# A change to a kernel

A Trainium2 kernel in raw Bass. Each change is traced through the code before it is run; then its result is given, and at the end why.

## The inputs

From the reference program:

~~~python
D_MODEL = 1024
BATCH = 1
SEQ = 256
DEPTH = 2
DEC_BATCH = 8
DEC_SEQ = 8
PAST_LEN = 2048
PAGE_SIZE = 128
N_EVEN = (DEPTH + 1) // 2
N_ODD = DEPTH // 2
NORM_EPS = 1e-6
MLA_HEADS = 8
MLA_NOPE = 64
MLA_ROPE = 32
MLA_V = 64
MLA_Q_RANK = 384
MLA_KV_RANK = 256
MLA_LAT = MLA_KV_RANK + MLA_ROPE
MLA_SCALE = (MLA_NOPE + MLA_ROPE) ** -0.5
ROPE_THETA = 10000.0
Q_BLOCK = 128
RWKV_HEADS = 8
RWKV_HEAD = 64
RWKV_DIM = RWKV_HEADS * RWKV_HEAD
RWKV_W_LORA = 64
RWKV_A_LORA = 64
RWKV_G_LORA = 128
RWKV_PROJ = 3 * RWKV_DIM + RWKV_W_LORA + RWKV_A_LORA + RWKV_G_LORA
RWKV_SPLITS = [RWKV_DIM, 2 * RWKV_DIM, 3 * RWKV_DIM, 3 * RWKV_DIM + RWKV_W_LORA, 3 * RWKV_DIM + RWKV_W_LORA + RWKV_A_LORA]
RWKV_LN_EPS = 64e-5
EVEN_IN = MLA_Q_RANK + MLA_LAT + RWKV_PROJ
EVEN_MIX = MLA_HEADS * MLA_V + RWKV_DIM
GLA_HEADS = 4
GLA_DK = 128
GLA_DV = 256
GLA_KDIM = GLA_HEADS * GLA_DK
GLA_VDIM = GLA_HEADS * GLA_DV
GLA_GATE_RANK = 16
GLA_GATE_NORM = 16.0
GLA_CHUNK = 64
D_FF = 2816
~~~

The reference program's inputs, by name, type and shape:

~~~text
x_prompt: float32 [1, 256, 1024]
x_sample: float32 [8, 8, 1024]
cache_mla: float32 [1, 160, 128, 288]
state_rwkv: float32 [1, 8, 8, 64, 64]
state_rwkv_shift: float32 [1, 8, 1792]
state_gla: float32 [1, 8, 4, 128, 256]
page_table: int32 [8, 16]
norm_mix_even: float32 [1, 1024]
norm_ffn_even: float32 [1, 1024]
w_in_even: float32 [1, 1024, 2464]
mla_q_norm: float32 [1, 384]
mla_kv_norm: float32 [1, 256]
mla_w_uq: float32 [1, 384, 768]
mla_w_uk: float32 [1, 256, 8, 64]
mla_w_uv: float32 [1, 256, 8, 64]
rwkv_mu: float32 [1, 1792]
rwkv_w0: float32 [1, 512]
rwkv_w2: float32 [1, 64, 512]
rwkv_a0: float32 [1, 512]
rwkv_a2: float32 [1, 64, 512]
rwkv_g2: float32 [1, 128, 512]
rwkv_k_k: float32 [1, 8, 64]
rwkv_k_a: float32 [1, 8, 64]
rwkv_r_k: float32 [1, 8, 64]
rwkv_ln_g: float32 [1, 8, 64]
rwkv_ln_b: float32 [1, 8, 64]
w_out_even: float32 [1, 1024, 1024]
ffn_w_gu_even: float32 [1, 1024, 5632]
ffn_w_down_even: float32 [1, 2816, 1024]
norm_mix_odd: float32 [1, 1024]
norm_ffn_odd: float32 [1, 1024]
w_in_odd: float32 [1, 1024, 3088]
gla_a2: float32 [1, 16, 512]
gla_ab: float32 [1, 512]
gla_norm: float32 [1, 4, 256]
w_out_odd: float32 [1, 1024, 1024]
moe_router: float32 [1, 1024, 8]
moe_w_gu: float32 [1, 8, 1024, 7168]
moe_w_down: float32 [1, 8, 3584, 1024]
final_norm: float32 [1024]
~~~

## The kernel

This version passes the check below. Parts that the changes do not touch are left out, as marked.

~~~python
from contextlib import ExitStack
import numpy as np
import concourse.bass as bass
from concourse import mybir
F32 = mybir.dt.float32
F32R = mybir.dt.float32r
I32 = mybir.dt.int32
ALU = mybir.AluOpType
ACT = mybir.ActivationFunctionType
AX_X = mybir.AxisListType.X
P = 128
D = 1024
DC = D // P
SEQ, NB, DS = 256, 8, 8
TOK = SEQ + NB * DS
TILES = [(0, P), (P, P), (2 * P, NB * DS)]
PAST, PAGE = 2048, 128
NPAGE = PAST // PAGE
H = 8
NOPE, ROPE, VD = 64, 32, 64
# ... lines 21 to 23 left out
RH, RD = 8, 64
RDIM = RH * RD
RPROJ = 3 * RDIM + 64 + 64 + 128
RT = RPROJ // P
# ... lines 28 to 34 left out
RC, GC = 64, 32
# ... lines 36 to 49 left out
def constants():
# ... lines 51 to 81 left out
    rot = np.zeros((ROPE, ROPE))
# ... lines 83 to 85 left out
    f["rot4"] = np.kron(np.eye(4), rot)
    for name, block in (("krep", np.eye(ROPE)), ("krot", rot)):
# ... lines 88 to 94 stand in the diff
    f["slots"] = np.broadcast_to(j, (P, P))[:, 0:96]
    f["token"] = 4 * (i + P * np.arange(3)[None, :])
    f["part_of"] = i // 32
    e = np.arange(NE)
    f["tie"] = np.broadcast_to((e[None, :] < e[:, None]).reshape(1, 64), (P, 64))
    c = np.arange(24)
# ... lines 101 to 103 left out
    cols, at, parts = {}, 0, []
    for k, a in f.items():
        a = np.ascontiguousarray(a, dtype=np.float32)
        cols[k] = (at, a.shape[1])
# ... lines 108 to 110 left out
class Signal:
    def __init__(self, sem):
        self.sem, self.n = sem, 0
# ... lines 114 to 118 left out
def model(nc, A, O):
# ... lines 120 to 122 left out
    def sem(name):
        names[0] += 1
        layer_sems.append(nc.alloc_semaphore(f"{name}_{names[0]}"))
        return layer_sems[-1]
# ... lines 127 to 131 left out
    def sbuf(scope, name, shape, dt=F32):
        names[0] += 1
        return scope.enter_context(nc.sbuf_tensor(f"{name}_{names[0]}", shape, dt))
    with ctx:
        CC, _ = constants()
        consts = sbuf(ctx, "consts", [P, sum(n for _, n in CC.values())])
        def C(name, rows=P, lo=0, hi=None):
            at, n = CC[name]
            return consts[0:rows, at + lo:at + (n if hi is None else hi)]
# ... lines 141 to 147 left out
        WIDE = [2048, 1536]
# ... lines 149 to 188 left out
        ps = [ctx.enter_context(nc.psum_tensor(f"bank{b}", [P, 512], F32)) for b in range(8)]
        dve_order, act_order, pool_order, stored = (Signal(ctx.enter_context(nc.semaphore(x))) for x in (
            "dve_order", "act_order", "pool_order", "stored"))
        def dv(v, ins):
            done(v, ins, dve_order)
# ... lines 194 to 197 left out
        def store(eng, dst, src):
            eng.dma_start(dst, src).then_inc(stored.sem, 16)
            stored.n += 16
        def load(eng, dst, src, sig):
            eng.dma_start(dst, src).then_inc(sig.sem, 16)
            sig.n += 16
# ... lines 204 to 230 left out
        def rms_steps(name, src, chunks, gain, dst, width, eps=EPS, bank=7, scratch=None):
# ... lines 232 to 256 left out
        def projection(name, w_dram, pieces, outs, src, norm=None):
            NS, NSP, NBK = 4, 3, 8
# ... lines 259 to 332 left out
        with ExitStack() as ev:
# ... lines 334 to 336 left out
            rwT = sbuf(ev, "rwT", [P, RT, TOK])
            with ExitStack() as ml:
# ... lines 339 to 348 left out
                with ExitStack() as st:
                    NS, NSP, NBK = 4, 3, 6
# ... lines 351 to 556 left out
                def turn_in(t, out, pair, e):
                    quad, x, part = turn_entry(e)
                    for n in range(4):
                        page = 4 * quad + n
                        cols = slice(n * P, (n + 1) * P)
# ... lines 562 to 567 left out
                def turn_dst(e):
                    quad, x, part = turn_entry(e)
                    cols = slice(quad * 512, (quad + 1) * 512)
# ... lines 571 to 573 left out
                with ExitStack() as qs:
                    qlT = sbuf(qs, "qlT", [P, 2, H, TOK])
                    qpT = sbuf(qs, "qpT", [P, 2, TOK])
                    with ExitStack() as st:
# ... lines 578 to 597 left out
                        with nc.Block() as block:
# ... lines 599 to 621 left out
                            def _(t):
# ... lines 623 to 660 left out
                                def scores(h):
                                    if h >= 3:
                                        t.wait_ge(p_exp, h - 2)
                                    for q0, k1, at in ((0, P, 0), (P, SEQ, P)):
                                        for c in range(3):
# ... lines 666 to 668 left out
                                            else:
                                                mm = t.matmul(ps[h % 3][:, at:at + k1], qpT[rows, h // 4, q0:q0 + P], kroT[rows, 0:k1], start=False, stop=True,
                                                              tile_position=(ROPE * (h % 4), 0))
# ... lines 672 to 768 left out
                            def _(v):
# ... lines 770 to 788 left out
                                src = ps[7][0:2 * ROPE, :].rearrange("p (h b t) -> p b h t", h=H, b=NB)
# ... lines 790 to 1014 left out
            with ExitStack() as rk:
                bF = sbuf(rk, "bF", [P, 4, TOK])
                kF = sbuf(rk, "kF", [P, 4, TOK])
                gT = sbuf(rk, "gT", [P, 4, TOK])
                bonus = sbuf(rk, "bonus", [P, 4, TOK])
                rowB = sbuf(rk, "rowB", [P, 3, RDIM])
                rowK = sbuf(rk, "rowK", [P, 3, RDIM])
                rowV = sbuf(rk, "rowV", [P, 3, RDIM])
                wend = sbuf(rk, "wend", [P, 4, 4])
                wends = sbuf(rk, "wends", [P, 4, NB])
                S0T = sbuf(rk, "S0T", [P, NB, 4, RD])
                with ExitStack() as st:
# ... lines 1027 to 1030 left out
                    g2 = sbuf(st, "g2", [P, RDIM])
                    lastc = sbuf(st, "last_cols", [P, 1 + NB, RT])
                    lastr = sbuf(st, "last_rows", [(1 + NB) * RT, P])
                    dif = sbuf(st, "dif", [P, RT, TOK])
                    tw = sbuf(st, "tw", [64, TOK])
                    sg = sbuf(st, "sg", [P, TOK])
# ... lines 1037 to 1053 stand in the diff
                            load(sp, shrow[:, :], A["state_rwkv_shift"][0], sh_in)
                            load(sp, lora[0:64, :], A["rwkv_w2"][0], lo_in)
                            load(sp, lora[64:128, :], A["rwkv_a2"][0], lo_in)
                            load(sp, g2[:, :], A["rwkv_g2"][0], lo_in)
                            for b in range(NB):
                                load(sp, srow[:, b, :].rearrange("v (h k) -> v h k", h=RH), A["state_rwkv"][0, b].rearrange("h v k -> v h k"), s_in)
# ... lines 1060 to 1062 left out
                            sp.wait_ge(stored.sem, stored.n)
                        @block.vector
                        def _(v):
                            v.tensor_copy(lastc[:, 0, :], rwT[:, :, SEQ - 1])
                            v.tensor_copy(lastc[:, 1:1 + NB, :], rwT[:, :, SEQ + DS - 1:TOK:DS].rearrange("p c b -> p b c")).then_inc(lc_ready, 1)
# ... lines 1068 to 1092 left out
                            v.wait_ge(kk_full, 1)
                            v.tensor_scalar(rn[:, 0:2, :], ps[4][:, 0:2 * RH].rearrange("p (i h) -> p i h", i=2), 1e-24, None, ALU.max)
                            v.tensor_scalar(rn[0:64, 2, :], ps[4][0:64, 2 * RH:3 * RH], 1e-24, None, ALU.max).then_inc(kk_var, 1)
# ... lines 1096 to 1099 left out
                            v.tensor_tensor(t3, t4, t3, ALU.subtract).then_inc(ex_in, 1)
                            v.wait_ge(kk_root, 1)
                            v.reciprocal(rn[:, 0:2, :], rn[:, 0:2, :])
                            v.reciprocal(rn[0:64, 2, :], rn[0:64, 2, :]).then_inc(rn_ready, 1)
# ... lines 1104 to 1111 left out
                            last.then_inc(bo_ready, 1)
                            for c in range(4):
                                v.wait_ge(bc_full, c + 1)
                                last = v.tensor_tensor(kk[:, c, :], kk[:, c, :], ps[4 + c][:, 0:TOK], ALU.mult)
                            last.then_inc(kk_ready, 1)
                            v.wait_ge(kk_ready, 1)
                            dv(v, v.tensor_tensor(bF[:, :, :], kk, t5, ALU.mult))
                            v.wait_ge(ex_out, 1)
                            for c in range(4):
                                v.tensor_tensor(bF[:, c, :], bF[:, c, :], kF[:, c, :], ALU.mult).then_inc(b_ready, 1)
                            v.wait_ge(b_ready, 4)
                            for c in range(4):
                                v.tensor_tensor(kF[:, c, :], kT[:, c, :], kF[:, c, :], ALU.mult).then_inc(k_ready, 1)
                            v.wait_ge(ex_out, 2)
                            v.scalar_tensor_tensor(out=AR[:, :, 0, :], in0=kk, scalar=-1.0, in1=t3, op0=ALU.mult, op1=ALU.mult)
                            v.wait_ge(ex_out, 3)
# ... lines 1128 to 1141 stand in the diff
                            def shifted(g):
                                for c in GROUPS[g]:
                                    last = s.activation(dif[:, c, 1:TOK], rwT[:, c, 0:TOK - 1], ACT.Copy, scale=V("rwkv_mu", c))
# ... lines 1145 to 1148 left out
                            s.activation(tw[:, :], rwT[0:64, 12, :], ACT.Tanh).then_inc(tg_ready, 1)
                            shifted(2)
                            shifted(3)
                            s.activation(sg[:, :], rwT[:, 13, :], ACT.Sigmoid).then_inc(tg_ready, 1)
                            for n in range(8):
                                s.wait_ge(lo_full, n + 1)
                                c = n % 4
                                dst, bias = (t3, "rwkv_w0") if n < 4 else (t5, "rwkv_a0")
                                s.activation(dst[:, c, :], ps[c][:, 0:TOK], ACT.Sigmoid, bias=V(bias, c)).then_inc(lo_act, 1)
                            s.wait_ge(kk_var, 1)
                            s.activation(rn[:, 0:2, :], rn[:, 0:2, :], ACT.Sqrt)
                            s.activation(rn[0:64, 2, :], rn[0:64, 2, :], ACT.Sqrt).then_inc(kk_root, 1)
# ... lines 1161 to 1166 stand in the diff
                                r = TILES[i][1]
                                s.activation(rx[0:r, i, :, :], rn[0:r, i, :].rearrange("p (h o) -> p h o", o=1).to_broadcast([r, RH, RD]), ACT.Copy).then_inc(rx_ready, 1)
                            s.wait_ge(ex_in, 1)
                            s.activation(kF[:, :, :], t4, ACT.Exp, scale=HALF_E).then_inc(ex_out, 1)
                            s.activation(t3, t3, ACT.Exp, scale=-HALF_E).then_inc(ex_out, 1)
                            s.activation(bonus[:, :, :], t4, ACT.Exp, scale=-HALF_E).then_inc(ex_out, 1)
                            for c in range(4):
                                s.wait_ge(lo_full, 9 + c)
                                s.activation(gT[:, c, :], ps[c][:, 0:TOK], ACT.Copy).then_inc(lo_act, 1)
# ... lines 1176 to 1185 stand in the diff
                            for c in range(RT):
                                mm = t.transpose(ps[0][:, c * NB:(c + 1) * NB], shrow[:, c * P:(c + 1) * P], C("ident", NB, 0, NB))
                            mm.then_inc(sh_full, 1)
                            t.wait_ge(lc_ready, 1)
                            t.transpose(ps[1][0:(1 + NB) * RT, 0:P], lastc[:, :, :].rearrange("p b c -> p (b c)"), C("ident")).then_inc(lr_full, 1)
# ... lines 1191 to 1194 left out
                            mm.then_inc(kk_full, 1)
# ... lines 1196 to 1199 left out
                            for n in range(8):
# ... lines 1201 to 1205 left out
                                else:
                                    mm = t.matmul(ps[c][:, 0:TOK], lora[64:128, c * P:(c + 1) * P], rwT[64:128, 12, :], start=True, stop=True)
                                mm.then_inc(lo_full, 1)
# ... lines 1209 to 1215 stand in the diff
                                t.wait_ge(lo_act, 5 + c)
                                t.matmul(ps[c][:, 0:TOK], g2[:, c * P:(c + 1) * P], sg[:, :], start=True, stop=True).then_inc(lo_full, 1)
                            t.wait_ge(kk_var, 1)
                            t.wait_ge(v_taken, 3)
                            for c in range(4):
                                for i, (lo, r) in enumerate(TILES):
                                    if c == 0:
                                        t.wait_ge(rx_ready, i + 1)
                                    mm = t.transpose(ps[4 + c][:, lo:lo + r], rx[0:r, i, 2 * c:2 * c + 2, :].rearrange("p h d -> p (h d)"), C("ident", r, 0, r))
                                mm.then_inc(bc_full, 1)
                            t.wait_ge(bo_ready, 1)
                            t.wait_ge(kk_ready, 1)
                            for c in range(4):
                                mm = t.matmul(ps[4 + c][:, 0:TOK], C("head_ones"), t2[:, c, :], start=True, stop=True)
                            mm.then_inc(bo_full, 1)
                            t.wait_ge(s_in.sem, 16 * NB)
                            for n in range(NB):
                                if n < 4:
                                    t.wait_ge(lo_act, 9 + n)
                                else:
                                    t.wait_ge(st_free, n - 3)
# ... lines 1237 to 1252 stand in the diff
                XT = sbuf(rk, "XT", [P, 3, RH, RC])
                with ExitStack() as st:
                    X = sbuf(st, "X", [P, 3, RH, RC])
                    T1 = sbuf(st, "T1", [P, 3, RH, RC])
                    b_full, b_ready, k_full, k_ready, xt_ready = (sem(x) for x in ("b_full", "b_ready", "k_full", "k_ready", "xt_ready"))
# ... lines 1258 to 1262 left out
                    with nc.Block() as block:
                        @block.tensor
                        def _(t):
                            def pairs(i, src, banks):
                                lo = TILES[i][0]
                                for pr in range(4):
                                    for par in range(2):
                                        for b in range(BLOCKS[i]):
                                            hs, js = slice(64 * par, 64 * par + 64), slice(lo + RC * b, lo + RC * b + RC)
# ... lines 1272 to 1280 left out
                            for i in range(3):
                                pairs(i, bF, (2 * i, 2 * i + 1)).then_inc(b_full, 1)
                            for li in range(5):
# ... lines 1284 to 1290 left out
                                if li < 3:
                                    if li:
                                        t.wait_ge(k_ready, li)
# ... lines 1294 to 1300 left out
                        def _(v):
# ... lines 1302 to 1310 left out
                            for i, (lo, r) in enumerate(TILES):
                                v.wait_ge(b_full, i + 1)
                                masked(BM, i, (2 * i, 2 * i + 1), b_ready)
                                v.wait_ge(b_ready, i + 1)
# ... lines 1315 to 1336 left out
                with ExitStack() as st:
                    NCH = SEQ // RC
                    ST = sbuf(st, "ST", [P, NCH + 1, 4, RD])
                    AV = sbuf(st, "AV", [P, 2, RH, 2, RD])
                    WU = sbuf(st, "WU", [P, 2, RH, 2, RD])
                    PT = sbuf(st, "PT", [P, NCH, 4, RD])
# ... lines 1343 to 1363 stand in the diff
                        return slice(RC * (c % 2), RC * (c % 2) + RC)
                    def four(bank, at):
# ... lines 1366 to 1368 left out
                    with nc.Block() as block:
                        @block.tensor
                        def _(t):
                            def head(h):
                                return slice(64 * (h % 2), 64 * (h % 2) + 64), h // 2, slice(h * RD, (h + 1) * RD)
                            def transitions(cs):
                                for pr in range(4):
                                    for c in cs:
                                        for h in (2 * pr, 2 * pr + 1):
                                            hs, _, cols = head(h)
# ... lines 1379 to 1383 left out
                            def own_terms(cs):
                                for pr in range(4):
                                    for c in cs:
                                        for h in (2 * pr, 2 * pr + 1):
                                            hs, _, cols = head(h)
# ... lines 1389 to 1396 left out
                            def step(c):
                                t.wait_ge(s_ready, c)
                                for h in range(RH):
                                    hs, pr, _ = head(h)
                                    mm = t.matmul(ps[7][hs, pr * RD:(pr + 1) * RD], PT[hs, c, pr, :], ST[hs, c, pr, :], start=True, stop=True)
                                mm.then_inc(s_full, 1)
                            def from_state(c):
                                for h in range(RH):
                                    hs, pr, _ = head(h)
# ... lines 1406 to 1421 stand in the diff
                                mm.then_inc(a_full, 1)
                                for h in range(RH):
                                    for c in (2 * i, 2 * i + 1):
                                        js, cols = block_of(c), slice(h * RD, (h + 1) * RD)
                                        mm = t.matmul(ps[2 + i][js, cols], KM[js, i, h, 0, :], rowV[js, i, cols], start=True, stop=True)
                                mm.then_inc(r_full, 1)
                            for h in range(RH):
                                hs, pr, _ = head(h)
# ... lines 1430 to 1433 left out
                            mm.then_inc(sy_full, 1)
                            for h in range(RH):
                                mm = t.matmul(ps[7][0:64, h * RD:(h + 1) * RD], KM[0:64, 2, h, 0, :], rowV[0:64, 2, h * RD:(h + 1) * RD], start=True, stop=True)
                            mm.then_inc(mv_full, 1)
                            t.wait_ge(a_ready, 2)
                            for i in range(2):
# ... lines 1440 to 1447 left out
                                if i == 0:
                                    t.wait_ge(sy_ready, 2)
                                    for pr in range(4):
                                        mm = t.transpose(ps[4][0:64, pr * P:(pr + 1) * P], SY[:, pr, 0, :], C("ident"))
                                    mm.then_inc(tr_full, 1)
# ... lines 1453 to 1459 left out
                            t.wait_ge(r2_ready, 1)
                            for h in range(RH):
                                mm = t.matmul(ps[4][0:64, h * RD:(h + 1) * RD], XT[0:64, 2, h, :], rhs2[:, h * RD:(h + 1) * RD], start=True, stop=True)
                            mm.then_inc(u2_full, 1)
# ... lines 1464 to 1469 left out
                            t.wait_ge(u2_ready, 1)
                            for h in range(RH):
                                hs, pr, cols = head(h)
                                out = ps[5][hs, pr * 64:(pr + 1) * 64]
                                t.matmul(out, U2[:, cols], BM[0:64, 2, h, 1, :], start=True, stop=False)
                                mm = t.matmul(out, rowV[0:64, 2, cols], KM[0:64, 2, h, 1, :], start=False, stop=True)
                            mm.then_inc(y2_full, 1)
                            step(2)
# ... lines 1478 to 1497 stand in the diff
                                i = c // 2
                                v.tensor_tensor(PT[:, c, :, :], four(P_BANK[c], 0), C("ident64").rearrange("p (o t) -> p o t", o=1).to_broadcast([P, 4, RD]), ALU.add)
                                return v.tensor_tensor(AR[:, :, 1, chunk(c)], four(P_BANK[c], 256), AR[:, :, 1, chunk(c)], ALU.add)
                            def decayed(c):
                                return wend[:, :, c:c + 1].to_broadcast([P, 4, RD])
                            def advance(c):
                                v.wait_ge(s_full, c)
                                if c % 2:
                                    v.wait_ge(q_act, c // 2 + 1)
                                v.tensor_tensor(ST[:, c + 1, :, :], Q[:, c, :, :], four(7, 0), ALU.add).then_inc(s_sum, 1)
# ... lines 1508 to 1527 stand in the diff
                            v.wait_ge(w_full, 2)
                            v.tensor_copy(WU[:, 0, 4:8, :, :].rearrange("p h a v -> p (h a v)"), ps[1][:, :]).then_inc(wu_dve, 1)
                            v.wait_ge(tr_full, 1)
                            v.tensor_copy(rhs2[:, :], ps[4][0:64, :]).then_inc(rhs_copied, 1)
                            v.wait_ge(w_full, 4)
                            v.tensor_copy(WU[:, 1, 4:8, :, :].rearrange("p h a v -> p (h a v)"), ps[3][:, :]).then_inc(wu_dve, 1)
# ... lines 1534 to 1539 stand in the diff
                            v.wait_ge(p_full, 1)
                            taken(1).then_inc(p_ready, 1)
                            v.wait_ge(p_full, 2)
# ... lines 1543 to 1577 stand in the diff
                                s.wait_ge(a_full, i + 1)
                                s.activation(AV[:, i, :, 0, :], ps[i][:, :].rearrange("p (h v) -> p h v", h=RH), ACT.Copy).then_inc(a_ready, 1)
                            s.wait_ge(sy_full, 1)
                            for q in range(2):
                                s.activation(SY[64 * q:64 * q + 64, :, :, :], ps[5 + q][64 * q:64 * q + 64, :].rearrange("p (c a t) -> p c a t", c=4, a=2),
                                             ACT.Copy).then_inc(sy_ready, 1)
# ... lines 1584 to 1588 left out
                                s.activation(Q[:, c, :, :], four(Q_BANK[c], 0), ACT.Copy)
                                s.activation(yv[:, :, chunk(c)], four(Q_BANK[c], 256), ACT.Copy).then_inc(q_act, 1)
                            s.wait_ge(y_full, NCH - 1)
# ... lines 1592 to 1610 stand in the diff
            with ExitStack() as first:
                hid = sbuf(first, "hid", [P, 2, FC, TOK], F32R)
# ... lines 1613 to 1621 left out
            rowV, rowE = (homes[n].rearrange("p (i n) -> p i n", i=3) for n in (3, 6))
# ... lines 1623 to 1639 left out
            ss_in = Signal(sem("ss_in"))
            with ExitStack() as st:
                NS, NSP = 4, 3
# ... lines 1643 to 1672 left out
                ga_in, z_full, ab_ready, ln_ready, ex_in, ex_out, mm_ready, at_full, at_free, row_full, row_free, u_full, u_taken, rc_full = (sem(x) for x in (
# ... lines 1674 to 1693 left out
                with nc.Block() as block:
                    @block.sync
                    def _(sp):
# ... lines 1697 to 1700 left out
                        for i in range(PIECES):
                            if i >= NS:
                                sp.wait_ge(split, i - NS + 1)
                            dst = ring[:, i % NS, 0:size(i)]
# ... lines 1705 to 1724 left out
                    def _(t):
# ... lines 1726 to 1737 left out
                        for m in range(6):
# ... lines 1739 to 1742 left out
                            if m == 1:
                                t.wait_ge(yr_ready, 1)
                                for c in range(4):
                                    t.matmul(ps[4 + c][:, 0:TOK], C("pick")[32 * c:32 * c + 32, :], yr[32 * c:32 * c + 32, :], start=True, stop=True,
                                             tile_position=(32 * c, 0)).then_inc(yr_full, 1)
# ... lines 1748 to 1773 left out
                        for i in range(DN0, ODD0):
# ... lines 1775 to 1779 left out
                            for m in range(4):
                                for q in range(n):
                                    k = k0 + q
                                    cols = slice(512 * q + P * m, 512 * q + P * (m + 1))
# ... lines 1784 to 2101 left out
            def load_piece(sp, gu, dn, i, s_):
# ... lines 2103 to 2105 left out
                else:
                    g, b = (0, 2 * (i - FIRST_DN)) if i < FIRST_DN + DC else (1, 2 * (i - FIRST_DN - DC))
                    src = dn[WIDE[0] * g:WIDE[0] * g + WIDE[g], :].rearrange("(p b) n -> p b n", p=P)[:, b:b + 2, :]
# ... lines 2109 to 2120 left out
            with ExitStack() as st:
                NS, NSP = 4, 3
# ... lines 2123 to 2752 left out
def kernel(**inputs):
# ... lines 2754 to 2756 left out
    arrays, A, O = {}, {}, {}
    for name, a in list(inputs.items()) + [("consts", constants()[1])]:
        a = np.ascontiguousarray(a)
        arrays[f"in_{name}"] = a
        A[name] = nc.dram_tensor(f"in_{name}", a.shape, mybir.dt.from_np(a.dtype), kind="ExternalInput").ap()
    for name, shape in _OUTS:
        O[name] = nc.dram_tensor(f"out_{name}", shape, F32, kind="ExternalOutput").ap()
# ... lines 2764 to 2766 left out
~~~

## The check

Each version is built for the chip and then run in the instruction-level simulator with its race detector on. The run must end, and the outputs must be finite and agree with the reference within bounds. A version can fail by a data race, a semaphore race, a deadlock, NaN or inf, wrong values, a read of memory that it has not written, or a refusal by the build. The simulator fills memory that was never written with NaN and refuses most reads of bytes that still belong to an earlier tile. The race detector takes semaphore waits and drains, with what follows from them, as order. Queue order serves between TensorE's matmuls and transposes, except in the row-tile case below; on another engine it does not order a compute instruction's write after an earlier compute instruction's read, whatever the distance. It also counts as data races, when nothing orders them, two engines on one PSUM bank and 32-partition quadrant, reads included; two matmuls from different row tiles of one tiling mode into one bank and quadrant; and two Pool instructions in which different Q7 cores both read or both write the same 16 partitions, the cores being counted from each operand's start partition. A wait on an engine's compute instruction covers its earlier compute instructions. Most reads of SBUF or PSUM bytes last written under another tensor's name are refused, padding included.

## Change 1, to the kernel above

~~~diff
--- before.py
+++ after.py
@@ -88,7 +88,7 @@
         f[name] = np.concatenate([np.tile(block, (1, 4)), np.zeros((P - ROPE, P))], 0)
     f["dup"] = np.concatenate([np.tile(np.eye(P)[:, q * ROPE:(q + 1) * ROPE], (1, 2)) for q in range(4)], 1)
     bsel = np.zeros((P, NB))
-    bsel[:64] = (i[:64] // DS == np.arange(NB)[None, :])
+    bsel[:] = (i % 64 // DS == np.arange(NB)[None, :])
     f["bsel"] = bsel
     f["msel"] = ((i // DS) % 4 == np.arange(4)[None, :])
     f["before"] = (i < j)
@@ -1037,17 +1037,19 @@
                     t1, t2, t3, t4, t5 = (sbuf(st, f"t{n}", [P, 4, TOK])[:, :, :] for n in range(5))
                     omu = sbuf(st, "one_minus_mu", [P, RT])
                     rn = sbuf(st, "kk_norm", [P, 3, RH])
+                    bks = sbuf(st, "sample_bk", [P, 2, 4, NB * DS])
                     rx = dif[:, :, :].rearrange("p c t -> p (c t)")[:, 0:3 * RDIM].rearrange("p (i h d) -> p i h d", i=3, h=RH)
                     GROUPS = [range(12, 14), range(4, 8), range(0, 4), range(8, 12)]
                     sh_in, s_in, lo_in = Signal(sem("shift_in")), Signal(sem("state_in")), Signal(sem("lora_in"))
                     (sh_full, lc_ready, lr_full, lr_ready, tmp_ready, mixed, st_full, st_free, tg_ready, lo_full, lo_act, sq_ready,
-                     kk_full, kk_var, kk_root, rn_ready, rx_ready, bc_full, kk_ready, ex_in, ex_out, bo_ready, bo_full, b_ready, k_ready, bonus_ready,
+                     kk_full, kk_var, kk_root, rn_ready, rx_ready, bc_full, kk_ready, ex_in, ex_out, bo_ready, bo_full, b_ready, k_ready, bks_ready, bonus_ready,
                      v_full, v_taken, row_full, row_act, row_dve) = (sem(x) for x in (
                          "shift_turned", "last_ready", "last_turned", "last_rows_ready", "shifted_ready", "mixed", "state_turned", "state_taken",
                          "tanh_ready", "lora_full", "lora_act", "kk_sq", "kk_sum", "kk_var", "kk_root", "kk_norm_ready", "norm_spread",
-                         "norm_full", "kk_ready", "exp_in", "exp_out", "bonus_in", "bonus_sum", "b_ready", "k_ready", "bonus_ready",
+                         "norm_full", "kk_ready", "exp_in", "exp_out", "bonus_in", "bonus_sum", "b_ready", "k_ready", "bks_ready", "bonus_ready",
                          "v_turned", "v_taken", "rows_turned", "rows_act", "rows_dve"))
                     kk, rT, kT, vT = t1, rwT[:, 0:4, :], rwT[:, 4:8, :], rwT[:, 8:12, :]
+                    ROWS = [rowB[:, 0, :], rowB[:, 1, :], rowK[:, 0, :], rowK[:, 1, :], rowB[:, 2, :]]
                     with nc.Block() as block:
                         @block.sync
                         def _(sp):
@@ -1128,14 +1130,19 @@
                             v.tensor_tensor(AR[:, :, 1, :], rT, bonus[:, :, :], ALU.mult)
                             v.tensor_copy(wend[:, :, :], bonus[:, :, RC - 1:SEQ:RC])
                             dv(v, v.tensor_copy(wends[:, :, :], bonus[:, :, SEQ + DS - 1:TOK:DS]))
+                            v.wait_ge(k_ready, 4)
+                            for n, src in enumerate((bF, kF)):
+                                for c in range(4):
+                                    last = v.tensor_tensor(bks[:, n, c, :].rearrange("p (b t) -> p b t", t=DS), src[:, c, SEQ:TOK].rearrange("p (b t) -> p b t", t=DS),
+                                                           wends[:, c, :].rearrange("p (b o) -> p b o", o=1).to_broadcast([P, NB, DS]), ALU.mult)
+                            last.then_inc(bks_ready, 1)
                             v.wait_ge(bo_full, 1)
                             for c in range(4):
                                 last = v.tensor_tensor(bonus[:, c, :], ps[4 + c][:, 0:TOK], vT[:, c, :], ALU.mult)
                             last.then_inc(bonus_ready, 1)
-                            for n in range(0, 6, 2):
+                            for n in (0, 2, 4):
                                 v.wait_ge(row_full, n + 1)
-                                r = TILES[n % 3][1]
-                                v.tensor_copy((rowB, rowK)[n // 3][0:r, n % 3, :], ps[n % 4][0:r, :]).then_inc(row_dve, 1)
+                                v.tensor_copy(ROWS[n], ps[n][:, :]).then_inc(row_dve, 1)
                             v.wait_ge(bonus_ready, 1)
                         @block.scalar
                         def _(s):
@@ -1161,6 +1168,8 @@
                             for i in range(3):
                                 s.wait_ge(v_full, i + 1)
                                 r = TILES[i][1]
+                                if i == 2:
+                                    s.activation(rowK[64:128, 2, :], ps[7][64:128, :], ACT.Copy)
                                 s.activation(rowV[0:r, i, :], ps[5 + i][0:r, :], ACT.Copy).then_inc(v_taken, 1)
                             s.wait_ge(rn_ready, 1)
                             for i in range(3):
@@ -1176,10 +1185,9 @@
                             for q in range(NB):
                                 s.wait_ge(st_full, q + 1)
                                 s.activation(S0T[:, q, :, :], ps[q % 4][:, 0:256].rearrange("p (c v) -> p c v", c=4), ACT.Copy).then_inc(st_free, 1)
-                            for n in range(1, 6, 2):
+                            for n in (1, 3):
                                 s.wait_ge(row_full, n + 1)
-                                r = TILES[n % 3][1]
-                                s.activation((rowB, rowK)[n // 3][0:r, n % 3, :], ps[n % 4][0:r, :], ACT.Copy).then_inc(row_act, 1)
+                                s.activation(ROWS[n], ps[n][:, :], ACT.Copy).then_inc(row_act, 1)
                         @block.tensor
                         def _(t):
                             t.wait_ge(sh_in.sem, 16)
@@ -1209,7 +1217,10 @@
                             t.wait_ge(mixed, 4)
                             for i, (lo, r) in enumerate(TILES):
                                 for c in range(4):
-                                    mm = t.transpose(ps[5 + i][0:r, c * P:(c + 1) * P], vT[:, c, lo:lo + r], C("ident"))
+                                    cols = slice(c * P, (c + 1) * P)
+                                    if i == 2:
+                                        t.matmul(ps[7][64:128, cols], vT[:, c, lo:lo + r], C("ident"), start=True, stop=True, tile_position=(0, 64))
+                                    mm = t.transpose(ps[5 + i][0:r, cols], vT[:, c, lo:lo + r], C("ident"))
                                 mm.then_inc(v_full, 1)
                             t.wait_ge(tg_ready, 2)
                             for c in range(4):
@@ -1237,16 +1248,20 @@
                                 for c in range(4):
                                     mm = t.transpose(ps[n % 4][:, c * RD:(c + 1) * RD], srow[:, n, c * P:(c + 1) * P], C("ident", RD, 0, RD))
                                 mm.then_inc(st_full, 1)
-                            for n in range(6):
-                                lo, r = TILES[n % 3]
-                                if n < 4:
-                                    t.wait_ge(st_free, n + 5)
-                                else:
-                                    t.wait_ge(row_act if n % 2 else row_dve, n // 2 - 1)
+                            for n in range(5):
+                                t.wait_ge(*((st_free, n + 5) if n < 4 else (bonus_ready, 1)))
+                                if n == 4:
+                                    t.wait_ge(bks_ready, 1)
                                 for c in range(4):
-                                    if n % 3 == 0:
-                                        t.wait_ge(b_ready if n < 3 else k_ready, c + 1)
-                                    mm = t.transpose(ps[n % 4][0:r, c * P:(c + 1) * P], (bF, kF)[n // 3][:, c, lo:lo + r], C("ident"))
+                                    cols = slice(c * P, (c + 1) * P)
+                                    if n < 4:
+                                        src, lo = (bF, kF)[n // 2], TILES[n % 2][0]
+                                        if n % 2 == 0:
+                                            t.wait_ge(b_ready if n < 2 else k_ready, c + 1)
+                                        mm = t.transpose(ps[n][:, cols], src[:, c, lo:lo + P], C("ident"))
+                                    else:
+                                        for q in range(2):
+                                            mm = t.matmul(ps[4][64 * q:64 * q + 64, cols], bks[:, q, c, :], C("ident"), start=True, stop=True, tile_position=(0, 64 * q))
                                 mm.then_inc(row_full, 1)
                 BM = sbuf(rk, "BM", [P, 3, RH, 2, RC])
                 KM = sbuf(rk, "KM", [P, 3, RH, 2, RC])
@@ -1343,21 +1358,18 @@
                     Q = sbuf(st, "Q", [P, NCH, 4, RD])
                     SY = sbuf(st, "SY", [P, 4, 2, 64])
                     rhs2 = sbuf(st, "rhs2", [64, RDIM])
-                    U2 = sbuf(st, "U2", [64, RDIM])
-                    ub = sbuf(st, "ub", [64, 2, NB, RD])
-                    vb = sbuf(st, "vb", [64, 2, NB, RD])
-                    SN = S0T
-                    NR = 8
-                    OB = (4, 6, 2, 3)
-                    srow2 = rwT[0:RD, :, :].rearrange("p c t -> p (c t)")[:, 0:NR * RDIM].rearrange("p (n k) -> p n k", n=NR)
+                    BKb = sbuf(st, "BKb", [P, RH, NB, RD])
+                    U2, UV2 = rowK[0:64, 2, :], rowK[:, 2, :]
+                    N_BANK = (0, 1, 4, 6)
+                    srow2 = rwT[0:RD, :, :].rearrange("p c t -> p (c t)")[:, 0:RDIM]
+                    news = rwT[:, :, :].rearrange("p c t -> p (c t)")[:, RDIM:5 * RDIM].rearrange("p (c b k) -> p c b k", c=4, b=NB)
                     yv = mixT[:, 4:8, :]
-                    row_out = [Signal(sem(f"row_out{n}")) for n in range(NR)]
                     (a_full, a_ready, r_full, r_ready, w_full, wu_act, wu_dve, p_full, p_ready, q_full, q_dve, q_act, s_full, s_sum, s_ready,
-                     y_full, y_added, sy_full, sy_ready, tr_full, mv_full, rhs_copied, r2_ready, u2_full, u2_ready, y2_full, y2_ready, blk_ready, n_full,
-                     n_ready, o_full, o_act, o_dve) = (sem(x) for x in (
+                     y_full, y_added, sy_full, sy_ready, tr_full, mv_full, rhs_copied, r2_ready, u2_full, u2_ready, y2_full, y2_ready, blk_ready, s0_ready, n_full,
+                     n_dve, n_act, o_full, o_act) = (sem(x) for x in (
                          "a_turned", "a_ready", "mv_first", "mv_ready", "w_full", "w_act", "w_dve", "p_full", "p_ready", "q_full", "q_dve", "q_act",
                          "s_full", "s_sum", "s_ready", "y_full", "y_added", "sy_full", "sy_ready", "sy_turned", "mv_full", "rhs_copied", "rhs2_ready", "u2_full",
-                         "u2_ready", "y2_full", "y2_ready", "blk_ready", "new_full", "new_ready", "row_full", "row_act", "row_dve"))
+                         "u2_ready", "y2_full", "y2_ready", "blk_ready", "state_decayed", "new_full", "new_dve", "new_act", "row_full", "row_act"))
                     def chunk(c):
                         return slice(RC * c, RC * c + RC)
                     def block_of(c):
@@ -1406,16 +1418,14 @@
                                     at = 256 * (c % 2) + pr * RD
                                     mm = t.matmul(ps[2 + c // 2][hs, at:at + RD], ST[hs, c, pr, :], AR[hs, pr, 1, chunk(c)], start=True, stop=True)
                                 mm.then_inc(y_full, 1)
-                            def new_states(hs_):
-                                for h in hs_:
-                                    h0, pr = 64 * (h % 2), h // 2
-                                    t.wait_ge(blk_ready, h + 1)
-                                    if h % 2 == 0 and pr >= 2:
-                                        t.wait_ge(n_ready, pr - 1)
-                                    out = ps[pr % 2][h0:h0 + 64, :]
-                                    t.matmul(out, rowB[0:64, 2, h * RD:(h + 1) * RD], ub[:, h % 2, :, :].rearrange("p b v -> p (b v)"), start=True, stop=False)
-                                    mm = t.matmul(out, rowK[0:64, 2, h * RD:(h + 1) * RD], vb[:, h % 2, :, :].rearrange("p b v -> p (b v)"), start=False, stop=True)
-                                    mm.then_inc(n_full, 1)
+                            def new_states(pr):
+                                for b in range(NB):
+                                    for h in (2 * pr, 2 * pr + 1):
+                                        hs, _, _ = head(h)
+                                        t.matmul(ps[N_BANK[pr]][hs, b * RD:(b + 1) * RD], S0T[:, b, pr, :], C("ident")[:, hs], start=True, stop=False, tile_position=(0, hs.start))
+                                        mm = t.matmul(ps[N_BANK[pr]][hs, b * RD:(b + 1) * RD], UV2[:, h * RD:(h + 1) * RD], BKb[:, h, b, :], start=False, stop=True,
+                                                      tile_position=(0, hs.start))
+                                mm.then_inc(n_full, 1)
                             for i in range(2):
                                 for pr in range(4):
                                     mm = t.transpose(ps[i][:, pr * P:(pr + 1) * P], AR[:, pr, 0, P * i:P * (i + 1)], C("ident"))
@@ -1478,20 +1488,19 @@
                             from_state(2)
                             t.wait_ge(q_dve, 2)
                             t.wait_ge(q_act, 2)
-                            new_states((0, 1))
+                            t.wait_ge(blk_ready, 1)
+                            t.wait_ge(s0_ready, 1)
+                            new_states(0)
                             step(3)
+                            new_states(1)
                             from_state(3)
-                            new_states(range(2, RH))
+                            new_states(2)
+                            new_states(3)
                             t.wait_ge(s_ready, NCH)
-                            t.wait_ge(y_added, NCH - 1)
-                            t.wait_ge(n_ready, 4)
-                            for n in range(1 + NB):
-                                if n >= 4:
-                                    t.wait_ge(o_dve if n % 2 else o_act, n // 2 - 1)
-                                for pr in range(4):
-                                    src = ST[:, NCH, pr, :] if n == 0 else SN[:, n - 1, pr, :]
-                                    mm = t.transpose(ps[OB[n % 4]][0:RD, pr * P:(pr + 1) * P], src, C("ident"))
-                                mm.then_inc(o_full, 1)
+                            t.wait_ge(y2_ready, 1)
+                            for pr in range(4):
+                                mm = t.transpose(ps[5][0:RD, pr * P:(pr + 1) * P], ST[:, NCH, pr, :], C("ident"))
+                            mm.then_inc(o_full, 1)
                         @block.vector
                         def _(v):
                             def taken(c):
@@ -1508,20 +1517,16 @@
                                 v.wait_ge(s_sum, c)
                                 v.tensor_tensor(ST[:, c + 1, :, :], ST[:, c + 1, :, :], decayed(c), ALU.mult).then_inc(s_ready, 1)
                             def y_add(c):
-                                v.wait_ge(y_full, c)
+                                v.wait_ge(y_full, 1 if c == 1 else NCH - 1)
                                 v.tensor_tensor(yv[:, :, chunk(c)], yv[:, :, chunk(c)], four(2 + c // 2, 256 * (c % 2)), ALU.add).then_inc(y_added, 1)
-                            sel = C("bsel", 64).rearrange("p (b o) -> p b o", o=1).to_broadcast([64, NB, RD])
                             def spread(h):
-                                if h >= 2:
-                                    v.wait_ge(n_full, h - 1)
-                                v.tensor_tensor(ub[:, h % 2, :, :], U2[:, h * RD:(h + 1) * RD].rearrange("p (o v) -> p o v", o=1).to_broadcast([64, NB, RD]), sel, ALU.mult)
-                                v.tensor_tensor(vb[:, h % 2, :, :], rowV[0:64, 2, h * RD:(h + 1) * RD].rearrange("p (o v) -> p o v", o=1).to_broadcast([64, NB, RD]), sel,
-                                                ALU.mult).then_inc(blk_ready, 1)
-                            def new_state(pr):
-                                v.wait_ge(n_full, 2 * pr + 2)
-                                dv(v, v.tensor_tensor(SN[:, :, pr, :], S0T[:, :, pr, :], ps[pr % 2][:, :].rearrange("p (b v) -> p b v", b=NB), ALU.add))
-                                v.tensor_tensor(SN[:, :, pr, :], SN[:, :, pr, :], wends[:, pr, :].rearrange("p (b o) -> p b o", o=1).to_broadcast([P, NB, RD]),
-                                                ALU.mult).then_inc(n_ready, 1)
+                                return v.tensor_tensor(BKb[:, h, :, :], rowB[:, 2, h * RD:(h + 1) * RD].rearrange("p (o v) -> p o v", o=1).to_broadcast([P, NB, RD]),
+                                                       C("bsel").rearrange("p (b o) -> p b o", o=1).to_broadcast([P, NB, RD]), ALU.mult)
+                            def new_out(pr):
+                                v.wait_ge(n_full, pr + 1)
+                                v.tensor_copy(news[:, pr, :, :].rearrange("p b k -> p (b k)"), ps[N_BANK[pr]][:, :]).then_inc(n_dve, 1)
+                            for h in range(4):
+                                spread(h)
                             for i in range(2):
                                 v.wait_ge(r_full, i + 1)
                                 v.tensor_copy(AV[:, i, :, 1, :], ps[2 + i][:, :].rearrange("p (h v) -> p h v", h=RH)).then_inc(r_ready, 1)
@@ -1534,6 +1539,12 @@
                             v.wait_ge(mv_full, 1)
                             v.wait_ge(rhs_copied, 1)
                             v.tensor_tensor(rhs2[:, :], rhs2[:, :], ps[7][0:64, :], ALU.add).then_inc(r2_ready, 1)
+                            for pr in range(4):
+                                last = v.tensor_tensor(S0T[:, :, pr, :], S0T[:, :, pr, :], wends[:, pr, :].rearrange("p (b o) -> p b o", o=1).to_broadcast([P, NB, RD]), ALU.mult)
+                            last.then_inc(s0_ready, 1)
+                            for h in range(4, RH):
+                                last = spread(h)
+                            last.then_inc(blk_ready, 1)
                             v.wait_ge(q_full, 1)
                             v.tensor_tensor(ST[:, 1, :, :], four(Q_BANK[0], 0), decayed(0), ALU.mult).then_inc(s_ready, 1)
                             v.tensor_copy(yv[:, :, chunk(0)], four(Q_BANK[0], 256)).then_inc(q_dve, 1)
@@ -1543,35 +1554,22 @@
                             taken(2)
                             taken(3).then_inc(p_ready, 1)
                             v.wait_ge(u2_full, 1)
-                            v.tensor_copy(U2[:, :], ps[4][0:64, :]).then_inc(u2_ready, 1)
+                            v.tensor_copy(U2, ps[4][0:64, :]).then_inc(u2_ready, 1)
                             advance(1)
                             v.wait_ge(q_full, 2)
                             v.tensor_copy(Q[:, 2, :, :], four(Q_BANK[2], 0))
                             v.tensor_copy(yv[:, :, chunk(2)], four(Q_BANK[2], 256)).then_inc(q_dve, 1)
-                            v.wait_ge(u2_ready, 1)
-                            spread(0)
-                            spread(1)
                             v.wait_ge(q_dve, 2)
                             advance(2)
                             v.wait_ge(y2_full, 1)
                             v.tensor_tensor(yv[:, :, SEQ:TOK], SY[:, :, 1, :], four(5, 0), ALU.add).then_inc(y2_ready, 1)
-                            spread(2)
                             advance(3)
-                            spread(3)
-                            new_state(0)
                             y_add(1)
-                            spread(4)
+                            new_out(0)
                             y_add(2)
-                            spread(5)
-                            new_state(1)
                             y_add(3)
-                            spread(6)
-                            spread(7)
-                            new_state(2)
-                            new_state(3)
-                            for n in range(1, 1 + NB, 2):
-                                v.wait_ge(o_full, n + 1)
-                                v.tensor_copy(srow2[:, n % NR, :], ps[OB[n % 4]][0:RD, :]).then_inc(o_dve, 1)
+                            v.wait_ge(n_full, 3)
+                            new_out(2)
                         @block.scalar
                         def _(s):
                             for i in range(2):
@@ -1592,19 +1590,19 @@
                             for c in range(4):
                                 s.activation(hT[:, c, :], bonus[:, c, :], ACT.Identity, bias=V("rwkv_ln_b", c))
                             s.activation(hT[:, 4:8, :], gT[:, :, :], ACT.Copy)
-                            for n in range(0, 1 + NB, 2):
-                                s.wait_ge(o_full, n + 1)
-                                if n >= NR:
-                                    s.wait_ge(row_out[n % NR].sem, 16 * (n // NR))
-                                s.activation(srow2[:, n % NR, :], ps[OB[n % 4]][0:RD, :], ACT.Copy).then_inc(o_act, 1)
+                            for pr in (1, 3):
+                                s.wait_ge(n_full, pr + 1)
+                                s.activation(news[:, pr, :, :].rearrange("p b k -> p (b k)"), ps[N_BANK[pr]][:, :], ACT.Copy).then_inc(n_act, 1)
+                            s.wait_ge(o_full, 1)
+                            s.activation(srow2, ps[5][0:RD, :], ACT.Copy).then_inc(o_act, 1)
                         @block.sync
                         def _(sp):
-                            for n in range(1 + NB):
-                                sp.wait_ge(o_dve if n % 2 else o_act, n // 2 + 1)
-                                dst = O["new_rwkv_prompt"][0, 0] if n == 0 else O["new_rwkv_sample"][0, n - 1]
-                                load(sp, dst.rearrange("h v k -> v h k"), srow2[:, n % NR, :].rearrange("v (h k) -> v h k", h=RH), row_out[n % NR])
-                            for n in range(NR):
-                                sp.wait_ge(row_out[n].sem, row_out[n].n)
+                            for pr in range(4):
+                                sp.wait_ge(n_act if pr % 2 else n_dve, pr // 2 + 1)
+                                store(sp, O["new_rwkv_sample"][0, :, 2 * pr:2 * pr + 2].rearrange("b h v k -> (h v) b k"), news[:, pr, :, :])
+                            sp.wait_ge(o_act, 1)
+                            store(sp, O["new_rwkv_prompt"][0, 0].rearrange("h v k -> v h k"), srow2.rearrange("v (h k) -> v h k", h=RH))
+                            sp.wait_ge(stored.sem, stored.n)
         next_part()
         with ExitStack() as od:
             FC, GU, KG, HALF = DFF // P, DFF // 256, DC // 2, 2048
~~~

### Trace

1. The hunks in order.
   - `bsel` is filled on all 128 rows.
   - `bks` [P,2,4,64], `bks_ready` and `ROWS` are added.
   - DVE forms `bks` from `bF`, `kF` and `wends`, and row copies go through `ROWS`.
   - ScalarE copies `ps[7][64:128]` to `rowK[64:128, 2]`.
   - ScalarE row copies become n = 1, 3.
   - TensorE writes v rows to `ps[7][64:128]` as well.
   - Row turns go from 6 to 5, and the last one fills `ps[4]`.
   - `BKb` replaces `U2`, `ub` and `vb`; `U2`/`UV2` alias `rowK[:,2,:]`; `news` and `srow2` lie in `rwT`.
   - `new_states` uses banks 0, 1, 4, 6.
   - The tail turns only the prompt state, in `ps[5]`.
   - DVE spreads early, scales `S0T` in place, and changes the `y_add` waits.
   - ScalarE copies pairs 1 and 3 and then the prompt row; sync makes four stores plus one.

2. `bsel`: `i % 64 // DS` gives 0..7 on rows 0..63 and again on 64..127. `i` is [P,1], because the old comparison gave (64,8). No use of rows 64..127 appears in the printed lines outside `spread`; any other use would be in the lines left out.

3. `bks` inputs. Is `kF` final? The k products increment `k_ready` four times, and the new `v.wait_ge(k_ready, 4)` covers them. `bF` is covered by `b_ready` 4, and `wends` by `dv`. `bonus` is overwritten afterwards, but `dv` on the `wends` copy covers the earlier reads of `bonus`. Shapes: [P,8,8] times `wends[:, c, :]` broadcast to [P,8,8]. The old result was (S0 + Σub)·wend; the new one is S0·wend + Σu(b·wend), which is the same.

4. V rows. For i = 2, lhsT is [128,64] and the identity gives [64,128] at partitions 64..127, tile (0,64). The transposes write partitions 0..63 of the same bank from row tile 0, so the column tiles and quadrants are disjoint. Per the Trainium skill's PSUM page, `first_mm` clears only the quadrants written, so the halves do not disturb each other. The third `v_full` increment comes after every matmul of i = 2; ScalarE waits for 3, copies the upper half, then the lower half with `v_taken`. TensorE waits `v_taken` 3 before reusing bank 7. Closed.

5. Row turns by hand.
   - n = 0: bF, lo 0, bank 0, after `st_free` 5 (state 4 was in bank 0) to `rowB[:,0]`.
   - n = 1: bF, lo 128, bank 1, `st_free` 6, ScalarE to `rowB[:,1]`.
   - n = 2: kF, `k_ready`, bank 2 to `rowK[:,0]`.
   - n = 3: bank 3 to `rowK[:,1]`.
   - n = 4: bank 4 after `bonus_ready` 1, which follows DVE's last read of `ps[4..7]`; rows 0..63 are b and 64..127 are k, to `rowB[:,2]`.

   DVE waits `row_full` 1, 3, 5 and ScalarE 2, 4; five increments exist. Does DVE block TensorE? `bks_ready` and `bonus_ready` both come before its first `row_full` wait, and `bo_full` needs only `bo_ready` and `kk_ready`. No cycle.

6. `UV2`: who writes its bytes? Rows 64..127 come from ScalarE in the earlier block. Rows 0..63 come from `v.tensor_copy(U2, ps[4][0:64, :])`, and TensorE waits `u2_ready` before the y2 matmuls and so before `new_states`. Both are under `rowK`. The old k rows in that slot have no other printed reader; `KM` is built from `kF`.

7. `BKb`: eight spreads, each [P,8,64], both inputs starting at partition 0. Heads 0..3 are issued first and 4..7 carry `blk_ready`, which covers the earlier ones. `rowB[:,2]` is written on all 128 partitions in step 5.

8. In-place `S0T`: could TensorE still be reading it for the `SY` term? Those matmuls end at `sy_full`, before `mv_full` in TensorE order. DVE waits `mv_full` 1 before the scaling. `new_states` waits `s0_ready` 1. Closed by those two waits.

9. `new_states(0)` for b = 0, h = 0: S0T [128 k, 64 v] against `ident[:, 0:64]` gives [v,k] of head 0 at partitions 0..63; the second matmul adds UV2[:,0:64]ᵀ·BKb over 128 rows. h = 1 picks identity columns 64..127 into partitions 64..127. The start flag clears bits of a whole bank × two quadrants, but each group is closed by its own second matmul before the next start in those quadrants. For b = 7 the columns are 448..511. Row tile is 0 throughout.

10. Are banks 4 and 6 free? Bank 4 held u2, drained by `u2_ready`, and earlier the turned `SY`, drained by `rhs_copied`. Bank 6 held `SY`, drained by `sy_ready` 2. `P_BANK` and `Q_BANK` are left out, but `step(2)` waits `s_ready` 2, which DVE issues after every `taken`, and `q_dve` 2 and `q_act` 2 drain all Q copies. So any choice is covered. Banks 0 and 1 are covered likewise.

11. Bank 3: `from_state(2)` and `from_state(3)` both write `ps[3]`, so a DVE read between them would be a collision. `y_add(2)` now waits `y_full` 3, and calls for c = 1, 2, 3 give exactly three increments. `y_add(1)` reads `ps[2]`, which has no later writer. The bank hazard that the removed `n_full` waits covered is covered by this one.

12. Bank 5: `ST[:, NCH]` turns wait `y2_ready` 1, after DVE's read of `four(5,0)`, and `s_ready` 4. `s_ready` gets one from ST[1] and three from `advance`. ScalarE waits `o_full` 1.

13. DVE tail: `new_out(0)` waits `n_full` 1, issued before `step(3)`; `advance(3)` waits `s_full` 3, also from TensorE, which waits for nothing later in DVE. `new_out(2)` waits 3. ScalarE waits 2 and 4. The `u2_ready` wait that was dropped guarded only the old spreads.

14. `news`: columns 512..2559 of 4480, and `srow2` 0..511, disjoint. Upper rows of `rwT` are newly overwritten; its readers were in earlier blocks, and none is printed here. Stores: (h v) merges as 64·64 and 64 strides, giving [128,8,64] against the same source shape. `n_dve` 1, `n_act` 1, `n_dve` 2, `n_act` 2 match pairs 0..3. Sync then waits the whole of `stored.n`.

15. Space: `BKb` adds 16 KiB and 10 KiB leaves, so 6 KiB more; `bks` is 2 KiB. The full total cannot be formed from the printed lines. The printed tensors live in the last scope reach about 143 KiB, which leaves room for the unseen ones.

16. The riskiest new access is the in-place scaling of `S0T`, closed by `mv_full` 1 and `s0_ready` 1; next is the read of bank 3, closed by `y_full` 3. No fault was found on the printed lines; what remains is the unseen space total and other uses of `bsel`. The forecast is a pass.

Verdict before the run: it passes the check (chance of passing: 84 in 100).

### Result

The version passed the check. It also gave the right result on a Trainium2 chip.

## Why change 1 passed

A near version failed with a data race:

~~~text
PsumBankConflict: PSUM bank conflict (core 0): PE WRITE(bank3) and the earlier DVE READ(bank3) both use PSUM bank 3, partitions 0-31, and nothing orders them: the earlier instruction is DVE instruction #415 and engine PE is only synchronized with DVE instructions through #409.
Prior Instruction I-6237 : DVE TensorTensor wait:S[y_full_255]>=2 out=[dt.float32@mixT_24_set+1408:[[2560, 128], [320, 4], [1, 64]]] in=[dt.float32@mixT_24_set+1408:[[2560, 128], [320, 4], [1, 64]], dt.float32@bank3_set:[[512, 128], [1, 256]]] op=AluOpType.add  update:S[y_added_256]++1
[cut]
~~~

From that version to this one:

~~~diff
--- before.py
+++ after.py
@@ -1518,5 +1518,5 @@
                                 v.tensor_tensor(ST[:, c + 1, :, :], ST[:, c + 1, :, :], decayed(c), ALU.mult).then_inc(s_ready, 1)
                             def y_add(c):
-                                v.wait_ge(y_full, c)
+                                v.wait_ge(y_full, 1 if c == 1 else NCH - 1)
                                 v.tensor_tensor(yv[:, :, chunk(c)], yv[:, :, chunk(c)], four(2 + c // 2, 256 * (c % 2)), ALU.add).then_inc(y_added, 1)
                             def spread(h):
~~~

The easiest place to break was bank 3. `from_state(2)` and `from_state(3)` both write `ps[2 + c // 2]`, which is bank 3, and `y_add(2)` reads it. In the old order DVE ran `spread(4)`, with its wait `n_full` 3, before `y_add(2)`. TensorE issued the third `n_full` after `from_state(3)`, so that wait kept the read behind the write. The change moves the spreads early and drops this wait. The replacement is `v.wait_ge(y_full, 1 if c == 1 else NCH - 1)`: with NCH = 4, `y_add(2)` waits for 3, which `from_state(3)` completes.

The near version had `v.wait_ge(y_full, c)`. Its message names the DVE read of `bank3_set` with `wait:S[y_full_255]>=2`, and a PE write of bank 3 that nothing orders after it. The write is not named by id; it is likely `from_state(3)`, the remaining writer of that bank. The columns differ (256 apart), but the rule, stated by the check and by the Trainium skill's PSUM page, goes by bank and quadrant, not address. `y_add(1)` may wait for 1, since it reads bank 2, which no later printed line writes.

The trace in hindsight. The forecast was right. Step 11 decided it: it names both writers of `ps[3]`, the DVE read between them and the `y_full` 3 wait, which is exactly the near version's failure. The 6 KiB growth (16 less 10), the 2 KiB of `bks`, about 143 KiB of printed tensors and columns 512..2559 of 4480 all recount. Steps 2, 14 and 15 left other uses of `bsel`, later readers of `rwT` and the space total open; the pass settles these for the build and simulator. Step 8 rested on the left-out `SY` matmuls, step 10 on the unprinted `P_BANK` and `Q_BANK`, and step 11's count on the left-out call of `from_state(1)`.

To carry over. When a change removes or moves waits on one semaphore, check whether they also held another read behind a later TensorE write to the same PSUM bank, and count the replacement wait against the last writer of that bank, even where the columns differ.
